# A change to a kernel

A Trainium2 kernel in raw Bass. Each change is traced through the code before it is run; then its result is given, and at the end why.

## The inputs

From the reference program:

~~~python
D_MODEL = 1024
BATCH = 1
SEQ = 256
DEPTH = 2
DEC_BATCH = 8
DEC_SEQ = 1
PAST_LEN = 2048
PAGE_SIZE = 128
N_MIXERS = 2
N_RWKV = (DEPTH + 1) // 2
N_MLA = DEPTH // 2
RW_HEAD = 64
RW_HEADS = D_MODEL // RW_HEAD
RW_DECAY_LORA = 64
RW_AAA_LORA = 64
RW_MV_LORA = 32
RW_GATE_LORA = 128
RW_GN_EPS = 64e-5
MLA_HEADS = 16
MLA_Q_LORA = 384
MLA_KV_LORA = 256
MLA_NOPE = 64
MLA_ROPE = 32
MLA_V = 64
MLA_SCALE = (MLA_NOPE + MLA_ROPE) ** -0.5
ROPE_THETA = 10000.0
Q_BLOCK = 128
PEER_HEADS = 8
PEER_N_KEYS = 128
PEER_N_EXPERTS = PEER_N_KEYS * PEER_N_KEYS
PEER_TOPK = 16
PEER_D_KEY = 256
PEER_BLOCK = 128
NORM_EPS = 1e-6
kernel_name = 'rwkv7_mla_peer_hybrid_step'
F32 = jnp.float32
~~~

The reference program's inputs, by name, type and shape:

~~~text
x_prompt: float32 [1, 256, 1024]
x_sample: float32 [8, 1, 1024]
cache_ckv: float32 [1, 160, 128, 256]
cache_kpe: float32 [1, 160, 128, 32]
page_table: int32 [8, 16]
state_wkv: float32 [1, 8, 16, 64, 64]
state_shift: float32 [1, 8, 1024]
norm_mix: float32 [2, 1024]
norm_ffn: float32 [2, 1024]
rw_mu: float32 [1, 6, 1024]
rw_w_in: float32 [1, 3, 1024, 1024]
rw_w0: float32 [1, 1024]
rw_w1: float32 [1, 1024, 64]
rw_w2: float32 [1, 64, 1024]
rw_a0: float32 [1, 1024]
rw_a1: float32 [1, 1024, 64]
rw_a2: float32 [1, 64, 1024]
rw_v0: float32 [0, 1024]
rw_v1: float32 [0, 1024, 32]
rw_v2: float32 [0, 32, 1024]
rw_g1: float32 [1, 1024, 128]
rw_g2: float32 [1, 128, 1024]
rw_k_k: float32 [1, 1024]
rw_k_a: float32 [1, 1024]
rw_r_k: float32 [1, 16, 64]
rw_ln_w: float32 [1, 1024]
rw_ln_b: float32 [1, 1024]
rw_w_out: float32 [1, 1024, 1024]
mla_w_in: float32 [1, 1024, 672]
mla_q_norm: float32 [1, 384]
mla_kv_norm: float32 [1, 256]
mla_w_qb: float32 [1, 384, 1536]
mla_w_kvb: float32 [1, 256, 2048]
mla_qn_nope: float32 [1, 64]
mla_qn_rope: float32 [1, 32]
mla_kn_nope: float32 [1, 64]
mla_kn_rope: float32 [1, 32]
mla_w_out: float32 [1, 1024, 1024]
peer_w_q: float32 [2, 1024, 2048]
peer_sub_keys: float32 [2, 2, 128, 128]
peer_u: float32 [2, 16384, 1024]
peer_v: float32 [2, 16384, 1024]
~~~

## The kernel

This version passes the check below. Parts that the changes do not touch are left out, as marked.

~~~python
from contextlib import ExitStack
import numpy as np
import concourse.bass as bass
from concourse import mybir
F32 = mybir.dt.float32
F32R = mybir.dt.float32r
F16 = mybir.dt.float16
I32 = mybir.dt.int32
U32 = mybir.dt.uint32
ALU = mybir.AluOpType
ACT = mybir.ActivationFunctionType
AX = mybir.AxisListType
P = 128
D = 1024
DC = D // P
NP_ = 256
# ... lines 17 to 19 left out
CH = 64
# ... lines 21 to 52 left out
HALF = P // 2
# ... lines 54 to 139 left out
    def next(self, sem, k=1):
        v = self.n.get(id(sem), 0) + k
        self.n[id(sem)] = v
        self.eng.wait_ge(sem, v)
# ... lines 144 to 147 left out
def build(nc, x_t, shift_t, vecs, consts, wmasks, rope, wstream, sub_keys, mla_w, page_table, cache_t, cache_n,
          state, y_out, ckv_out, kpe_out, wkv_p_out, shift_out, wkv_s_out):
    ctx = ExitStack()
    with ctx:
        def sb(name, cols, dt=F32):
            return ctx.enter_context(nc.sbuf_tensor(name, [P, cols], dt))
        def sem(name):
            return ctx.enter_context(nc.semaphore(name))
# ... lines 156 to 177 left out
        ps = ctx.enter_context(nc.psum_tensor("ps", [P, 8, 512], F32))
# ... lines 179 to 212 left out
        Rb = A(DC * NP_, DC, NP_)
# ... lines 214 to 228 left out
        Kb = over(xx, DC * NP_, DC, NP_)
# ... lines 230 to 234 left out
        q4 = lambda a: a.rearrange("p (q n) -> p q n", q=4)
        par = [slice(0, CH), slice(CH, P)]
# ... lines 237 to 250 left out
        LT, MTm, ArkT, ArbT, NTa, NTb, Xs, XTs = ([a[:, i * 256:(i + 1) * 256] for a in (flat[0], more[0])]
                                                  for i in range(8))
        Zs = [a[:, 0:256] for a in (flat[1], more[1])]
        RHS, BKrow, nWU = ([a[:, 256 + i * 512:256 + (i + 1) * 512] for a in (flat[1], more[1])] for i in range(3))
        Vrow = [a[:, 1792:2048].rearrange("p (j h v) -> p j h v", j=2, h=2) for a in (flat[1], more[1])]
        NTl = [[NTa[x], NTb[x]] for x in range(2)]
# ... lines 257 to 260 left out
        def halves(name, cols, at):
            assert at + cols <= ARENA
            return nc.alloc_sbuf_tensor_at(name, [P, cols], F32R, offset=arena_at + 4 * at)
# ... lines 264 to 284 left out
        S = A(2 * 16 * P, 2, 16, P)
# ... lines 286 to 294 left out
        abu = A(2 * 2 * P).bitcast(U32).rearrange("p (i two n) -> p i two n", i=2, two=2)
# ... lines 296 to 299 left out
        key_of = lambda i, k: i16f[:, i].rearrange("p (h two) k -> p h two k", two=2)[:, :, k, :
# ... lines 301 to 359 left out
        SS = A(NPG, PAGES, HEADS)
        small = A(10 * P, 10, P)
        accT = A(2 * P, 2, NS, HEADS)
        cnew = A(2 * P, 2, NS, HEADS)
        PRf = rs8.rearrange("p c t -> p (c t)")
        PRW = NPAGE * HEADS
        cpN = [flat_of(x)[:, i * KVL:(i + 1) * KVL] for x in (qn, kn) for i in range(8)]
        qbd = rsb[:, 0:NS * 4 * HEADS].rearrange("p (b n) -> p b n", b=NS)
        acc_rows = rsb[0:2 * HEADS, NS * 4 * HEADS:NS * 4 * HEADS + KVL]
        fold = rsb[0:2 * HEADS, NS * 4 * HEADS + KVL:NS * 4 * HEADS + KVL + HEADS]
        assert FIXED + NS * 4 * HEADS + KVL + HEADS <= FIXED + 3 * T
        uk_hi, uk_lo = halves("uk_hi", 2 * KQ, sqb_at), halves("uk_lo", 2 * KQ, XN_AT)
        v_hi = halves("v_hi", NHI * KVL, ukT_at)
        v_lo = [halves(f"v_lo{i}", 8 * KVL, rows_at + i * N3) for i in range(2)]
        p_both = halves("p_both", 2 * NPAGE * 2 * HEADS, qm_at)
        assert 2 * KQ <= N3 and NHI * KVL <= DC * KVL
        pg_hi, pg_lo = halves("pg_hi", 4 * KVL, o_at), halves("pg_lo", 4 * KVL, o_at + 4 * KVL)
        uk_half = [a[:, :].rearrange("p (c n) -> p c n", c=2) for a in (uk_hi, uk_lo)]
        key_cols = [a[:, :, HEADS:HEADS + D] for a in uk_half]
        query_cols = [[a[:, :, s * (HEADS + D):s * (HEADS + D) + HEADS] for a in uk_half] for s in range(2)]
        window = lambda req, t: slice(req % 2 * HEADS + t * THIRD, req % 2 * HEADS + min((t + 1) * THIRD, D + HEADS))
        score_at = lambda req: (2, D - 2 * THIRD) if req % 2 else (0, 0)
        key_at = lambda req: 0 if req % 2 else HEADS
        late = lambda n: n >= PAGES - NHI
        upper_row = lambda n: (uk_hi if late(n) else v_hi)[:, n % NHI * KVL:(n % NHI + 1) * KVL]
        lower_row = lambda n: v_lo[n % NSLOT // 8][:, n % 8 * KVL:(n % 8 + 1) * KVL]
        p_pair = [p_both[:, i * NPAGE * 2 * HEADS:(i + 1) * NPAGE * 2 * HEADS].rearrange("p (g n) -> p g n", g=NPAGE)
                  for i in range(2)]
        pg_half = [a[:, :].rearrange("p (g c n) -> p g c n", g=4, c=2) for a in (pg_hi, pg_lo)]
        ptab = ctx.enter_context(nc.sbuf_tensor("ptab", [1, PAGES], I32))
        consts_in = sem("consts_in")
        more_in = sem("more_in")
        slot_in = [sem(f"slot_in{i}") for i in range(RING)]
        tile_used = sem("tile_used")
        bank_free = [sem(f"bank_free{i}") for i in range(8)]
        for_act = sem("for_act")
        for_dve = sem("for_dve")
        dve_step = sem("dve_step")
        act_step = sem("act_step")
        sq_ready = sem("sq_ready")
        rsq_in = sem("rsq_in")
        rsq_out = sem("rsq_out")
        xn_ready = sem("xn_ready")
        mix_ready = sem("mix_ready")
        lora_ready = sem("lora_ready")
        stat_ready = sem("stat_ready")
        root_ready = sem("root_ready")
        proj_copied = sem("proj_copied")
        smp_ready = sem("smp_ready")
        smp_rows = sem("smp_rows")
        smp_out = sem("smp_out")
        smp_back = sem("smp_back")
        st_in = [sem(f"st_in{i}") for i in range(2)]
        st_done = sem("st_done")
        st_step = sem("st_step")
        st_kk = sem("st_kk")
        st_sum = sem("st_sum")
        st_rr = sem("st_rr")
        st_out = sem("st_out")
        ysm_out = sem("ysm_out")
        ysm_back = sem("ysm_back")
        ysm_T = sem("ysm_T")
        ld_scaled = sem("ld_scaled")
        cum_ready = sem("cum_ready")
# ... lines 424 to 430 stand in the diff
        x_ready = [sem(f"x_ready{x}") for x in range(2)]
        xt_ready = [sem(f"xt_ready{x}") for x in range(2)]
        rhs_ready = [sem(f"rhs_ready{x}") for x in range(2)]
        nwu_ready = [sem(f"nwu_ready{x}") for x in range(2)]
        ab_ready = sem("ab_ready")
        pair_done = sem("pair_done")
        state_ready = sem("state_ready")
        y_ready = sem("y_ready")
        yg_ready = sem("yg_ready")
        cen_ready = sem("cen_ready")
        sqc_ready = sem("sqc_ready")
        x_added = sem("x_added")
        xn_part = sem("xn_part")
        out_made = sem("out_made")
        sum_done = sem("sum_done")
        q_copied = sem("q_copied")
        s_copied = sem("s_copied")
        sel_ready = sem("sel_ready")
        oh_used = sem("oh_used")
        oh2_made = sem("oh2_made")
        oh2g_made = sem("oh2g_made")
        ohlow_made = sem("ohlow_made")
        low_ready = sem("low_ready")
        xhi_ready = sem("xhi_ready")
        hi_ready = sem("hi_ready")
        lo_ready = sem("lo_ready")
        xlo_ready = sem("xlo_ready")
        part_used = sem("part_used")
        skb_in = sem("skb_in")
        hhi_ready = sem("hhi_ready")
        h_ready = sem("h_ready")
        shift_sent = sem("shift_sent")
        wkv_sent = sem("wkv_sent")
        lat_sent = sem("lat_sent")
        y_sent = sem("y_sent")
        pr_exp = sem("pr_exp")
        gate_in = sem("gate_in")
        gate_exp = sem("gate_exp")
        smp_decay = sem("smp_decay")
        mla_in = sem("mla_in")
        kp_ready = sem("kp_ready")
        lat_ready = sem("lat_ready")
        heads_ready = sem("heads_ready")
        qm_ready = sem("qm_ready")
        neg_ready = sem("neg_ready")
        p_ready = sem("p_ready")
        pt_ready = sem("pt_ready")
        o_ready = sem("o_ready")
        oT_copied = sem("oT_copied")
        qs_ready = sem("qs_ready")
        qp_ready = sem("qp_ready")
        page_in = [sem(f"page_in{i}") for i in range(4)]
        kp_in = [sem(f"kp_in{i}") for i in range(3)]
        kp_used = sem("kp_used")
        vhi_ready = sem("vhi_ready")
        vlo_ready = sem("vlo_ready")
        pp_ready = sem("pp_ready")
        sqp_ready = sem("sqp_ready")
        sqp_used = sem("sqp_used")
        m1_ready = sem("m1_ready")
        dg_ready = sem("dg_ready")
        pr_in = sem("pr_in")
        natp_in = [sem(f"natp_in{i}") for i in range(NSLOT)]
        ukhi_ready = sem("ukhi_ready")
        uk_ready = sem("uk_ready")
# ... lines 496 to 512 left out
        def page(eng, stream, at, dst, signal, rows=slice(0, P), cols=slice(0, KVL)):
            phys = eng.value_load(ptab[0:1, bass.ds(at, 1)], min_val=0, max_val=POOL - 1)
            eng.dma_start(dst, stream[bass.ds(phys, 1), rows, cols].rearrange("o p n -> (o p) n")).then_inc(signal, 16)
        @block.sync
        def _(sp):
# ... lines 518 to 526 left out
            def load(n, at, it=0, step=0):
# ... lines 528 to 530 left out
                src = wstream[at, :, :] if step == 0 else \
                    wstream[bass.ds(it * (2 * step) + at, 1), :, :].rearrange("o p n -> (o p) n")
                sp.dma_start(ring[:, s * D:(s + 1) * D], src).then_inc(slot_in[s], 16)
            def pairs(n, at):
                with sp.Fori(0, 6) as it:
                    for k in range(2 * RING):
                        load(n + k, at + 4 * (k // 2) + k % 2, it, 2 * RING)
                for k in range(12 * RING, 12 * RING + 2):
                    load(n + k, at + 4 * (k // 2) + k % 2)
            def experts(first):
                for half in range(2):
                    n, at = first + HALF * half, first + P * half
                    for k in range(2):
                        load(n + k, at + k)
                    pairs(n + 2, at + 2)
                for half in range(2):
                    n, at = first + P + HALF * half, first + P * half
                    pairs(n, at + 4)
                    for k in range(HALF - 2, HALF):
                        load(n + k, at + P - HALF + k)
# ... lines 551 to 582 left out
            def own(ins):
                steps[0] += 1
                ins.then_inc(st_step, 1)
                pool.wait_ge(st_step, steps[0])
# ... lines 587 to 664 left out
        def _(pe):
            w = Seen(pe)
            taken = [0] * 8
            def take(b, n=1):
                if taken[b]:
                    pe.wait_ge(bank_free[b], taken[b])
                taken[b] += n
# ... lines 672 to 674 left out
            def mm(out, lhsT, rhs, start=True, stop=True, **kw):
                return nc.tensor.matmul(out, lhsT, rhs, start=start, stop=stop, **kw)
# ... lines 677 to 719 left out
            def peer(layer):
# ... lines 721 to 723 left out
                for g in range(16 + 1):
# ... lines 725 to 732 left out
                    if g >= 1:
# ... lines 734 to 739 left out
                        last.then_inc(for_act, 1)
# ... lines 741 to 744 left out
                last.then_inc(for_act, 1)
# ... lines 746 to 807 left out
                        hidden(LEAD_U + g * GROUP_U + k)
                    hidden(LEAD_U + g * GROUP_U + GROUP_U - 1)
                marks["done", layer] = list(taken)
                for n in range(4):
                    outputs(n)
                with pe.Fori(0, 8) as it:
                    for n in range(4, 19):
                        outputs(n, it)
                for n in range(124, P):
                    outputs(n)
            pe.wait_ge(consts_in, 16 * 3)
            row_norm()
            take(0)
            wt = tile(TILES["k"])
            for c in range(DC):
                w.next(mix_ready)
                last = mm(ps[:, 0, 0:T], wt[:, c, :], mix[0][:, c, :], c == 0, c == DC - 1)
            last.then_inc(tile_used, 1)
            w.next(xn_ready)
            project(TILES["k"] + 1, 7, mix[0], banks=(1, 2, 3, 0))
            for m, (name, rows) in enumerate([("w1", 64), ("a1", 64), ("g1", 128)]):
                w.next(mix_ready)
                project(TILES[name], 1, mix[(1 + m) % 3], banks=(m,), rows=rows)
            for name, src, rows in [("w2", lw, 64), ("a2", la, 64), ("g2", lg, 128)]:
                w.next(lora_ready)
                wt = tile(TILES[name])
                for o in range(DC):
                    take(o % 4)
                    last = mm(ps[:, o % 4, 0:T], wt[0:rows, o, :], src[0:rows, :])
                    last.then_inc(tile_used if o == DC - 1 else for_act, 1)
            pe.wait_ge(more_in, 16 * 5)
            w.next(stat_ready)
            head_sums(tmp_t, 4)
            w.next(mix_ready)
            project(TILES["r"], 6, mix[1])
            head_spread(rs_rw)
            project(TILES["r"] + 6, 2, mix[1], banks=(2, 3))
            w.next(mix_ready)
            project(TILES["v"], 5, mix[2])
            def sample_rows(js):
                w.next(smp_ready)
                for j in js:
                    for half in range(2):
                        b = 4 + (2 * j + half) % 4
                        take(b)
                        for c in range(4):
                            last = turn(ps[0:NS, b, c * P:(c + 1) * P], smp[:, j, half * 4 + c, :])
                        last.then_inc(for_act, 1)
            sample_rows((0, 1, 4, 5))
            project(TILES["v"] + 5, 3, mix[2], banks=(1, 2, 3))
            w.next(stat_ready)
            group_sums(bon_t, DC, C("bd64"))
            sample_rows((2, 3))
            w.next(ops_ready)
            acc = dict(start=False, stop=True, skip_group_check=True)
            eye = [C("ident")[par[f], f * CH:(f + 1) * CH] for f in range(2)]
            eye4 = [eye[f].unsqueeze(1).broadcast_to([CH, 4, CH]) for f in range(2)]
            def chunk_products(c):
                take(0)
                for i, src in enumerate([v_t, Kb]):
                    for j in range(2):
                        last = turn(ps[:, 0, (2 * i + j) * P:(2 * i + j + 1) * P], src[:, c, j * P:(j + 1) * P])
                last.then_inc(for_act, 1)
                take(1)
# ... lines 872 to 881 stand in the diff
                                cols = slice((2 * j + f) * CH, (2 * j + f + 1) * CH)
                                for h in range(2):
                                    last = mm(ps[par[f], bank0 + h, (2 * i + j) * CH:(2 * i + j + 1) * CH],
                                              stat[par[h], c, cols], moving[par[h], c, cols])
                    last.then_inc(for_dve, 1)
            def begin(x):
                w.next(rows_act)
                w.next(ab_ready)
                take(x)
                for q in range(4):
                    for f in range(2):
                        last = mm(ps[par[f], x, q * CH:(q + 1) * CH], q4(MTm[x])[par[f], q, :],
                                  Vrow[x][par[f], q % 2, q // 2, :])
                last.then_inc(for_act, 1)
                take(6 + x)
                take(2 + x)
                w.next(nt_ready[x])
                for f in range(2):
                    mm(ps[par[f], 2 + x, 0:256], eye[f], eye4[f], stop=True, skip_group_check=True)
                for f in range(2):
                    last = nc.tensor.matmul(ps[par[f], 2 + x, 0:256], eye[f], NTl[x][0][par[f], :], **acc)
                last.then_inc(for_act, 1)
                for f in range(2):
                    mm(ps[par[f], 6 + x, 0:256], eye[f], eye4[f], stop=True, skip_group_check=True)
                for q in range(4):
                    for f in range(2):
                        last = nc.tensor.matmul(ps[par[f], 6 + x, q * CH:(q + 1) * CH], q4(NTl[x][0])[par[f], q, :],
                                                eye[f], **acc)
                last.then_inc(for_dve, 1)
            def level_z(x, lev):
                w.next(nt_ready[x])
                w.next(x_ready[x])
                take(4 + x)
                for q in range(4):
                    for f in range(2):
                        last = mm(ps[par[f], 4 + x, q * CH:(q + 1) * CH], q4(NTl[x][lev % 2])[par[f], q, :],
                                  q4(Xs[x])[par[f], q, :])
                last.then_inc(for_act, 1)
            def level_x(x, lev):
                w.next(z_ready[x])
                w.next(xt_ready[x])
                if lev < 5:
                    for q in range(4):
                        for f in range(2):
                            last = nc.tensor.matmul(ps[par[f], 6 + x, q * CH:(q + 1) * CH],
                                                    q4(XTs[x])[par[f], q, :], q4(Zs[x])[par[f], q, :], **acc)
                    last.then_inc(for_dve, 1)
                for q in range(4):
                    for f in range(2):
                        last = nc.tensor.matmul(ps[par[f], 2 + x, q * CH:(q + 1) * CH],
                                                q4(Zs[x])[par[f], q, :], q4(XTs[x])[par[f], q, :], **acc)
                last.then_inc(for_act, 1)
            def solve(x):
                w.next(xt_ready[x])
                w.next(rhs_ready[x])
                take(x)
                for q in range(4):
                    for f in range(2):
# ... lines 940 to 968 stand in the diff
                for x in range(2):
                    chunk_products(c + x)
                for x in range(2):
                    begin(x)
                for lev in range(1, 6):
                    for x in range(2):
                        level_z(x, lev)
                    for x in range(2):
                        level_x(x, lev)
                for x in range(2):
                    solve(x)
                for x in range(2):
                    chunk_maps(x)
            w.next(pair_done, DC)
            def new_state(cc):
                w.next(state_ready)
                take(3)
                for c in range(DC):
                    for pr in par:
                        last = mm(ps[pr, 3, c * 64:(c + 1) * 64], ETi[pr, c, cc, :], Pst[cc - 1][pr, c, :])
                last.then_inc(for_dve, 1)
            def read_state(cc, part):
                if part[0] == 0:
                    take(cc - 1)
                for c in part:
                    for pr in par:
                        last = mm(ps[pr, cc - 1, c * 64:(c + 1) * 64], Pst[cc - 1][pr, c, :],
                                  Rb[pr, c, cc * 64:cc * 64 + 64])
                if part[-1] == DC - 1:
                    last.then_inc(for_dve, 1)
            new_state(1)
            read_state(1, range(DC // 2))
            new_state(2)
            read_state(1, range(DC // 2, DC))
            new_state(3)
            w.next(ysm_back, 16)
            take(4)
            for c in range(DC):
                last = turn(ps[:, 4, c * NS:(c + 1) * NS], y_row[:, c * P:(c + 1) * P], NS)
            last.then_inc(for_dve, 1)
            read_state(2, range(DC))
            read_state(3, range(DC))
            w.next(stat_ready)
            group_sums(y_t, DC, C("bd64"))
            take(0)
            for c in range(DC):
                w.next(sqc_ready)
                last = mm(ps[0:HEADS, 0, 0:T], C("to_head")[:, c * HEADS:(c + 1) * HEADS], tmp_t[:, c, :], c == 0, c == DC - 1)
            last.then_inc(for_dve, 1)
            def spread(c):
                take(4 + c % 4)
                mm(ps[:, 4 + c % 4, 0:T], C("of_head", D)[0:HEADS, c * P:(c + 1) * P], rs_rw).then_inc(for_dve, 1)
            w.next(root_ready)
            for c in range(4):
                spread(c)
            take(0)
            for o in range(1, 4):
                take(o)
            wts = [tile(TILES["rw_out"] + o) for o in range(4)]
            for c in range(DC):
                w.next(yg_ready)
                for o in range(4):
                    last = mm(ps[:, o, 0:T], wts[o][:, c, :], y_t[:, c, :], c == 0, c == DC - 1)
# ... lines 1032 to 1089 left out
            for c in range(DC):
# ... lines 1091 to 1093 left out
                last.then_inc(for_act, 1)
# ... lines 1095 to 1100 left out
            for j in range(2):
                for half in range(2):
# ... lines 1103 to 1107 left out
                    last.then_inc(for_act, 1)
# ... lines 1109 to 1241 left out
            for j in range(2):
                for half in range(2):
# ... lines 1244 to 1248 left out
                    last.then_inc(for_act, 1)
# ... lines 1250 to 1269 left out
        def _(dve):
# ... lines 1271 to 1273 left out
            def own(ins):
                steps[0] += 1
                ins.then_inc(dve_step, 1)
                dve.wait_ge(dve_step, steps[0])
            def tell(*sems):
                for s in sems:
                    dve.sem_inc(s, 1)
            def tt(out, a, b, op):
                return v.tensor_tensor(out, a, b, op)
# ... lines 1283 to 1385 left out
                def take(i, k):
                    return v.tensor_reduce(sel[:, i, k, :], eqs[k].rearrange("p h (a b) -> p (h a) b", a=TOPK), AX.X,
                                           ALU.add)
# ... lines 1389 to 1541 left out
            row_root()
            dve.wait_ge(more_in, 16 * 5)
            for c in range(DC):
                own(norm_chunk("norm_mix0", c))
                v.tensor_scalar(xx[:, c, 0:1], xn[:, c, 0:1], -1.0, None, ALU.mult)
                tt(xx[:, c, NP_:T], shift_sb[:, c, :], xn[:, c, NP_:T], ALU.subtract)
                own(tt(xx[:, c, 1:NP_], xn[:, c, 0:NP_ - 1], xn[:, c, 1:NP_], ALU.subtract))
                mixed(0, 2, c).then_inc(mix_ready, 1)
            tell(xn_ready)
            w.next(xn_ready)
            users = [TILES["k"] + 8, TILES["w1"] + 1, TILES["a1"] + 1]
            for m, mu in enumerate([1, 4, 5, 0, 3]):
                if m >= 2:
                    dve.wait_ge(tile_used, users[m - 2])
                for c in range(DC):
                    last = mixed(m + 1, mu, c)
                last.then_inc(mix_ready, 1)
            w.next(proj_copied)
            own(tt(kk_t, k_t, vb("k_k"), ALU.mult))
            tt(tmp_t, kk_t, kk_t, ALU.mult).then_inc(stat_ready, 1)
            w.next(proj_copied)
            own(v.tensor_scalar(ld_t, ld_t, -float(np.exp(-0.5)), None, ALU.mult))
            tell(ld_scaled)
            src = ld_t[:, :, 0:NP_]
            for lev in range(6):
                n = 1 << lev
                dst = cum[lev % 2]
                s4 = src.rearrange("p c (g t) -> p c g t", t=CH)
                d4 = dst.rearrange("p c (g t) -> p c g t", t=CH)
                v.tensor_copy(d4[:, :, :, 0:n], s4[:, :, :, 0:n])
                own(tt(d4[:, :, :, n:CH], s4[:, :, :, n:CH], s4[:, :, :, 0:CH - n], ALU.add))
                src = dst
            own(tt(Kb, cum[1], ld_t[:, :, 0:NP_], ALU.subtract))
            tell(cum_ready)
            w.next(proj_copied)
            own(v.scalar_tensor_tensor(bon_t, a_t, -1.0, vb("k_a"), ALU.add, ALU.mult))
            own(v.scalar_tensor_tensor(k_t, bon_t, 1.0, k_t, ALU.add, ALU.mult))
            head_roots(rs_rw, lambda rs, x: v.tensor_scalar(rs, x, 1e-24, None, ALU.max),
                       lambda c, x: tt(kk_t[:, c, :], kk_t[:, c, :], x, ALU.mult), 4)
            own(tt(a_t, a_t, kk_t, ALU.mult))
            w.next(e_ready)
            own(v.tensor_copy(lam, Rb.rearrange("p c (g t) -> p c g t", t=CH)[:, :, :, CH - 1]))
            tt(Kb, Kb, kk_t[:, :, 0:NP_], ALU.mult)
            dve.wait_ge(tile_used, TILES["g1"] + 1)
            own(tt(kb, Bb, k_t[:, :, 0:NP_], ALU.mult))
            own(tt(Bb, Bb, a_t[:, :, 0:NP_], ALU.mult))
            w.next(proj_copied)
            for j, src in ((0, r_t), (1, k_t), (4, a_t)):
                last = v.tensor_copy(smp[:, j, :, :], src[:, :, NP_:T])
            own(last)
            w.next(smp_decay)
            tell(smp_ready)
            tt(Rb, Rb, r_t[:, :, 0:NP_], ALU.mult)
            own(tt(bon_t, r_t, k_t, ALU.mult))
            own(tt(bon_t, bon_t, vb("r_k"), ALU.mult))
            tell(stat_ready)
            w.next(proj_copied)
            for j, src in ((2, v_t), (3, kk_t)):
                last = v.tensor_copy(smp[:, j, :, :], src[:, :, NP_:T])
            own(last)
            tell(smp_ready, ops_ready)
            take_sums(DC, lambda i: tt(bon_t[:, i, :], ps[:, i, 0:T], v_t[:, i, :], ALU.mult))
            def mask(m):
                return wm[:, m, :].unsqueeze(1).broadcast_to([P, 4, CH])
            def mask2(m):
# ... lines 1607 to 1623 stand in the diff
                tell(ab_ready, bank_free[4], bank_free[5])
            def level_x(x, lev):
                w.next(for_dve)
                own(v.tensor_copy(Xs[x], ps[:, 6 + x, 0:256]))
                tell(x_ready[x])
                if lev == 4:
                    tell(bank_free[6 + x])
                if lev + 2 < 6:
# ... lines 1632 to 1646 stand in the diff
                        dve.wait_ge(smp_out, 48)
                    chunk_rows(x)
                for lev in range(5):
                    for x in range(2):
                        level_x(x, lev)
                    if lev == 1:
                        sample_sums(c)
                sample_sums(c + 1)
                for x in range(2):
                    chunk_maps(c + x)
            lamb = lambda cc, rows=slice(0, P): lam[rows, :, cc].unsqueeze(2).broadcast_to([rows.stop - rows.start, DC, 64])
            half_of = lambda b: ps[:, b, :].rearrange("p (c v) -> p c v", c=DC)
            def new_state(cc):
                w.next(for_dve)
                own(tt(Pst[cc], half_of(3), Hk[:, :, cc, :], ALU.add))
                tell(bank_free[3])
                tt(Pst[cc], Pst[cc], lamb(cc), ALU.mult).then_inc(state_ready, 1)
            def read_state(cc):
                cols = slice(cc * 64, cc * 64 + 64)
                w.next(for_dve)
                own(tt(y_t[:, :, cols], half_of(cc - 1), y_t[:, :, cols], ALU.add))
                tell(bank_free[cc - 1])
            tt(Pst[0], Hk[:, :, 0, :], lamb(0), ALU.mult).then_inc(state_ready, 1)
            new_state(1)
            new_state(2)
            read_state(1)
            new_state(3)
            w.next(for_dve)
            own(v.tensor_copy(y_t[:, :, NP_:T], ps[:, 4, 0:DC * NS].rearrange("p (c b) -> p c b", c=DC)))
            tell(bank_free[4])
            read_state(2)
            read_state(3)
            tell(stat_ready)
            for c in range(DC):
                w.next(for_dve)
                own(v.scalar_tensor_tensor(y_t[:, c, :], ps[:, c, 0:T], -1.0 / 64, y_t[:, c, :], ALU.mult, ALU.add))
                tell(cen_ready, bank_free[c])
            w.next(for_dve)
            own(v.tensor_scalar(rs_rw, ps[0:HEADS, 0, 0:T], 1.0 / 64, GN_EPS, ALU.mult, ALU.add))
            tell(bank_free[0])
            root(rs_rw)
            tell(root_ready)
            for c in range(DC):
                y_c = y_t[:, c, :]
                w.next(for_dve)
                own(v.scalar_tensor_tensor(y_c, y_c, V("ln_w", c), ps[:, 4 + c % 4, 0:T], ALU.mult, ALU.mult))
                tell(bank_free[4 + c % 4])
                own(v.scalar_tensor_tensor(y_c, y_c, V("ln_b", c), bon_t[:, c, :], ALU.add, ALU.add))
                tt(y_c, y_c, g_t[:, c, :], ALU.mult).then_inc(yg_ready, 1)
            residual(TILES["rw_out"])
            peer(0)
            row_norm("norm_mix1")
            def mean_of(i, n):
                w.next(for_dve)
                own(v.tensor_scalar(rsb[:, i * T:(i + 1) * T], ps[:, 4 + i, 0:T], 1.0 / n, EPS, ALU.mult, ALU.add))
                tell(bank_free[4 + i])
            mean_of(0, QL)
            root(rsb[:, 0:T])
            for c in range(3):
                last = v.scalar_tensor_tensor(cq[:, c, :], cq[:, c, :], V("q_norm", c), rsb[:, 0:T], ALU.mult, ALU.mult)
            last.then_inc(lat_ready, 1)
            mean_of(1, KVL)
            mean_of(2, ROPE)
            root(rsb[:, T:3 * T])
# ... lines 1711 to 1784 left out
            def page_sums(n):
# ... lines 1786 to 1788 left out
                b, at = score_at(req)
# ... lines 1790 to 1792 left out
                own(v.tensor_copy(SN[:, n, 0:HEADS], ps[:, b0 + b, at:at + HEADS]))
# ... lines 1794 to 1939 left out
        def _(act):
            w = Seen(act)
            steps = [0]
            def own(ins):
                steps[0] += 1
                ins.then_inc(act_step, 1)
                act.wait_ge(act_step, steps[0])
            def fn(out, in_, func=ACT.Copy, **kw):
                return nc.scalar.activation(out, in_, func, **kw)
            def tell(*sems):
                for s in sems:
                    act.sem_inc(s, 1)
# ... lines 1952 to 1960 left out
            def peer(layer):
# ... lines 1962 to 1977 left out
                for g in range(17):
# ... lines 1979 to 1983 left out
                    if g >= 1:
                        w.next(for_act)
# ... lines 1986 to 1990 left out
                w.next(for_act)
# ... lines 1992 to 2046 left out
                    if g == NGROUP - 1:
                        last = 4 + (NSETS - 1) % 4
                        act.wait_ge(bank_free[last], done[last])
                        for m in range(WHI):
                            hidden_upper(m)
                    gelu(n)
                    upper(n + WHI)
                for n in range(5):
                    upper(P + n + WHI)
                    hidden_upper(n + WHI)
                act.wait_ge(part_used, p0 + P - LEAD_U)
                with act.Fori(0, 8) as it:
                    for n in range(5, 20):
                        upper(P + n + WHI, it)
                        hidden_upper(n + WHI, it)
            act.wait_ge(consts_in, 16 * 3)
            row_norm(True)
            def sample_rows(js):
                for j in js:
                    for half in range(2):
                        b = 4 + (2 * j + half) % 4
                        at = (j % 2) * D + half * 512
                        w.next(for_act)
                        own(fn(rows_sb[j // 2][:, at:at + 512], ps[0:NS, b, :]))
                        tell(smp_rows, bank_free[b])
            def copies(name, dst, lo, hi):
                for o in range(lo, hi):
                    act.wait_ge(tile_used, TILES[name] + o + 1)
                    own(fn(dst[:, o, :], ps[:, o % 4, 0:T]))
                    tell(bank_free[o % 4])
            copies("k", k_t, 0, 8)
            tell(proj_copied)
            for m, (name, dst, f, rows) in enumerate([("w1", lw, ACT.Tanh, 64), ("a1", la, ACT.Copy, 64),
                                                      ("g1", lg, ACT.Sigmoid, 128)]):
                act.wait_ge(tile_used, TILES[name] + 1)
                own(fn(dst[0:rows, :], ps[0:rows, m, 0:T], f))
                tell(lora_ready, bank_free[m])
            for name, dst in (("w2", ld_t), ("a2", a_t), ("g2", g_t)):
                for o in range(DC):
                    if o == DC - 1:
                        act.wait_ge(tile_used, TILES[name] + 1)
                    else:
                        w.next(for_act)
                    src = ps[:, o % 4, 0:T]
                    if name == "g2":
                        own(fn(dst[:, o, :], src))
                    else:
                        own(fn(dst[:, o, :], src, ACT.Sigmoid, bias=V("w0" if name == "w2" else "a0", o)))
                    tell(bank_free[o % 4])
                if name != "g2":
                    tell(proj_copied)
            copies("r", r_t, 0, 3)
            root(rs_rw)
            copies("r", r_t, 3, 6)
            w.next(ld_scaled)
            fn(smp[:, 5, :, :], ld_t[:, :, NP_:T], ACT.Exp).then_inc(smp_decay, 1)
            w.next(cum_ready)
            fn(Rb, cum[1], ACT.Exp)
            fn(Kb, Kb, ACT.Exp)
            fn(Bb, cum[1], ACT.Exp, scale=-1.0).then_inc(e_ready, 1)
            copies("r", r_t, 6, 8)
            tell(proj_copied)
            copies("v", v_t, 0, 5)
            sample_rows((0, 1, 4, 5))
# ... lines 2111 to 2122 stand in the diff
                tell(z_ready[x], bank_free[4 + x])
            def level_x(x, lev):
                w.next(for_act)
                own(fn(XTs[x], ps[:, 2 + x, 0:256]))
                tell(xt_ready[x])
                if lev == 5:
                    tell(bank_free[2 + x])
            def begin(x):
                w.next(for_act)
                own(fn(q4(RHS[x])[:, :, 64:128], q4(ps[:, x, 0:256])))
                tell(rhs_ready[x], bank_free[x])
                level_x(x, 0)
            def solve(x):
                w.next(for_act)
                own(fn(nWU[x], ps[:, x, :], ACT.Copy, scale=-1.0))
                tell(nwu_ready[x], bank_free[x])
            for c in range(0, DC, 2):
# ... lines 2140 to 2146 stand in the diff
                    for x in range(2):
                        level_z(x)
                    for x in range(2):
                        level_x(x, lev)
                for x in range(2):
                    solve(x)
            for c in range(DC):
                w.next(cen_ready)
                fn(tmp_t[:, c, :], y_t[:, c, :], ACT.Square).then_inc(sqc_ready, 1)
            root(rs_rw)
            act.wait_ge(shift_sent, 16)
            peer(0)
            row_norm()
            for o in range(6):
                act.wait_ge(tile_used, TILES["mla_in"] + o + 1)
                dst = cq[:, o, :] if o < 3 else ckv[:, o - 3, :] if o < 5 else kp
                own(fn(dst, ps[:, o % 4, 0:T]))
                tell(bank_free[o % 4])
                fn(sqb[:, o, :], dst, ACT.Square).then_inc(sq_ready, 1)
                if o == 3:
                    root(rsb[:, 0:T])
            root(rsb[:, T:3 * T])
            for o in range(12):
                act.wait_ge(tile_used, TILES["qb"] + o + 1)
                b = (o + 2) % 4
                dst = qn[:, o, :] if o < 8 else qr[:, o - 8, :]
                own(fn(dst, ps[:, b, 0:T]))
                tell(bank_free[b])
                if o < 8:
                    fn(sqb[:, o, :], dst, ACT.Square).then_inc(sq_ready, 1)
                else:
                    fn(o_t[:, o - 8, :], dst, ACT.Square).then_inc(sq_ready, 1)
            for o in range(DC):
                w.next(for_act)
                own(fn(kn[:, o, :], ps[:, o % 4, 0:T]))
                tell(bank_free[o % 4])
                if o == 0:
                    root(rs_mla)
                fn(sqb[:, o, :], kn[:, o, :], ACT.Square).then_inc(stat_ready, 1)
            root(rs8[:, 0:4, :])
            for j in range(2):
                for half in range(2):
                    w.next(for_act)
                    own(fn(vr[:, j, half * 512:(half + 1) * 512], ps[:, 2 * j + half, :]))
                    tell(bank_free[2 * j + half])
                    if j + half == 0:
                        root(rs_key)
            fn(key_cols[0], w_uk).then_inc(ukhi_ready, 1)
            def page_upper(n):
                act.wait_ge(page_in[n % 4], 16 * (n // 4 + 1))
                fn(pg_half[0][:, n % 4], cpT[n % 4][:, 0:2, :]).then_inc(pghi_ready, 1)
            def squares(n):
                b = 3 * (n % 2)
                w.next(keys_made)
                act.wait_ge(sqp_used, n + 1)
                own(fn(sqp[n % 2], ps[:, b:b + 3, 0:THIRD], ACT.Square))
                tell(sqp_ready, bank_free[b])
            def upper_value(n):
                act.wait_ge(natp_in[n % NSLOT], 16 * (n // NSLOT + 1))
                if n >= NHI and not late(n):
                    act.wait_ge(natp_used, n + 1 - NHI)
                fn(upper_row(n), cpN[n % NSLOT]).then_inc(vhi_ready, 1)
            def head_probs(h):
                s = h % 2
# ... lines 2211 to 2244 left out
            for j in range(2):
                for half in range(2):
                    w.next(for_act)
# ... lines 2248 to 2340 left out
~~~

## The check

Each version is built for the chip and then run in the instruction-level simulator with its race detector on. The run must end, and the outputs must be finite and agree with the reference within bounds. A version can fail by a data race, a semaphore race, a deadlock, NaN or inf, wrong values, a read of memory that it has not written, or a refusal by the build. The simulator fills memory that was never written with NaN and refuses most reads of bytes that still belong to an earlier tile.

## Change 1, to the kernel above

~~~diff
--- before.py
+++ after.py
@@ -424,7 +424,7 @@
         e_ready = sem("e_ready")
         ops_ready = sem("ops_ready")
         rows_act = sem("rows_act")
-        rows_dve = sem("rows_dve")
+        bk_ready = sem("bk_ready")
         nt_ready = [sem(f"nt_ready{x}") for x in range(2)]
         lt_ready = sem("lt_ready")
         z_ready = [sem(f"z_ready{x}") for x in range(2)]
@@ -872,10 +872,10 @@
                 for i, src in enumerate([Bb, kb]):
                     for j in range(2):
                         last = turn(ps[:, 1, (2 * i + j) * P:(2 * i + j + 1) * P], src[:, c, j * P:(j + 1) * P])
-                last.then_inc(for_dve, 1)
-                for bank0, moving in ((2, Kb), (4, Rb)):
-                    take(bank0)
-                    take(bank0 + 1)
+                last.then_inc(for_act, 1)
+                for bank0, moving, readers in ((2, Kb, 2), (4, Rb, 1)):
+                    take(bank0, readers)
+                    take(bank0 + 1, readers)
                     for i, stat in enumerate([Bb, kb]):
                         for j in range(2):
                             for f in range(2):
@@ -940,29 +940,30 @@
                         last = mm(ps[par[f], x, q * P:(q + 1) * P], q4(XTs[x])[par[f], q, :], q4(RHS[x])[par[f], q, :])
                 last.then_inc(for_act, 1)
             def chunk_maps(x):
-                w.next(rows_dve)
+                w.next(bk_ready)
                 w.next(nwu_ready[x])
-                take(4)
-                take(5)
+                b = 4 + 2 * x
+                take(b)
+                take(b + 1)
                 BK = BKrow[x].rearrange("p (i j h k) -> p i j h k", i=2, j=2, h=2)
                 four = [(h, f) for f in range(2) for h in range(2)]
                 for j in range(2):
                     at = lambda part: slice(part * P + j * CH, part * P + (j + 1) * CH)
                     for h, f in four:
-                        mm(ps[par[h], 4 + f, at(0)], q4(nWU[x])[par[f], 2 * h + j, 0:64],
+                        mm(ps[par[h], b + f, at(0)], q4(nWU[x])[par[f], 2 * h + j, 0:64],
                            q4(ArbT[x])[par[f], 2 * h + j, :])
                     for h, f in four:
-                        mm(ps[par[h], 4 + f, at(1)], Vrow[x][par[f], j, h, :], q4(ArkT[x])[par[f], 2 * h + j, :],
+                        mm(ps[par[h], b + f, at(1)], Vrow[x][par[f], j, h, :], q4(ArkT[x])[par[f], 2 * h + j, :],
                            True, False)
                     for h, f in four:
-                        mm(ps[par[h], 4 + f, at(1)], q4(nWU[x])[par[f], 2 * h + j, 64:128],
+                        mm(ps[par[h], b + f, at(1)], q4(nWU[x])[par[f], 2 * h + j, 64:128],
                            q4(ArbT[x])[par[f], 2 * h + j, :], False, True)
                     for h, f in four:
-                        mm(ps[par[h], 4 + f, at(2)], q4(nWU[x])[par[f], 2 * h + j, 0:64], BK[par[f], 0, j, h, :])
+                        mm(ps[par[h], b + f, at(2)], q4(nWU[x])[par[f], 2 * h + j, 0:64], BK[par[f], 0, j, h, :])
                     for h, f in four:
-                        mm(ps[par[h], 4 + f, at(3)], BK[par[f], 1, j, h, :], Vrow[x][par[f], j, h, :], True, False)
+                        mm(ps[par[h], b + f, at(3)], BK[par[f], 1, j, h, :], Vrow[x][par[f], j, h, :], True, False)
                     for h, f in four:
-                        last = mm(ps[par[h], 4 + f, at(3)], BK[par[f], 0, j, h, :],
+                        last = mm(ps[par[h], b + f, at(3)], BK[par[f], 0, j, h, :],
                                   q4(nWU[x])[par[f], 2 * h + j, 64:128], False, True)
                 last.then_inc(for_dve, 1)
             for c in range(0, DC, 2):
@@ -1607,17 +1608,12 @@
                 return wm[:, m, :].unsqueeze(1).unsqueeze(1).broadcast_to([P, 2, 2, CH])
             def chunk_rows(x):
                 w.next(for_dve)
-                own(v.tensor_copy(BKrow[x], ps[:, 1, :]))
-                tell(rows_dve, bank_free[1])
-                w.next(for_dve)
-                two = lambda a: a.rearrange("p (h n) -> p h n", h=2)
-                own(v.tensor_copy(two(LT[x]), ps[:, 2:4, 0:P]))
                 hj = lambda a: a.rearrange("p (h j n) -> p h j n", h=2, j=2)
                 hp = lambda a: a.rearrange("p h (j n) -> p h j n", j=2)
-                tt(q4(NTl[x][0]), q4(LT[x]), mask(2), ALU.mult).then_inc(nt_ready[x], 1)
-                own(tt(hj(MTm[x]), hp(ps[:, 2:4, P:2 * P]), mask2(0), ALU.mult))
-                tell(bank_free[2], bank_free[3])
-                tt(q4(NTl[x][1]), q4(LT[x]), mask(3), ALU.mult).then_inc(nt_ready[x], 1)
+                tt(hj(NTl[x][0]), hp(ps[:, 2:4, 0:P]), mask2(2), ALU.mult).then_inc(nt_ready[x], 1)
+                tt(hj(MTm[x]), hp(ps[:, 2:4, P:2 * P]), mask2(0), ALU.mult)
+                own(tt(hj(NTl[x][1]), hp(ps[:, 2:4, 0:P]), mask2(3), ALU.mult))
+                tell(nt_ready[x], bank_free[2], bank_free[3])
                 w.next(for_dve)
                 own(tt(hj(ArbT[x]), hp(ps[:, 4:6, 0:P]), mask2(1), ALU.mult))
                 own(tt(hj(ArkT[x]), hp(ps[:, 4:6, P:2 * P]), mask2(1), ALU.mult))
@@ -1632,15 +1628,16 @@
                     tt(q4(NTl[x][lev % 2]), q4(LT[x]), mask(2 + lev + 2), ALU.mult).then_inc(nt_ready[x], 1)
             def chunk_maps(c):
                 w.next(for_dve)
+                b = 4 + 2 * (c % 2)
                 chunks = lambda a: a.rearrange("p (j f t) -> p f j t", j=2, f=2)
-                part = lambda i: ps[:, 4:6, i * P:(i + 1) * P].rearrange("p f (j t) -> p f j t", j=2)
+                part = lambda i: ps[:, b:b + 2, i * P:(i + 1) * P].rearrange("p f (j t) -> p f j t", j=2)
                 blocks = lambda a: a.rearrange("p (j f) k -> p f j k", f=2)
                 own(tt(chunks(Rb[:, c, :]), part(0), chunks(Rb[:, c, :]), ALU.add))
                 own(v.tensor_copy(chunks(y_t[:, c, 0:NP_]), part(1)))
                 own(tt(blocks(ETi[:, c]), part(2),
                        C("stack")[:, 0:64].unsqueeze(1).unsqueeze(1).broadcast_to([P, 2, 2, 64]), ALU.add))
                 own(v.tensor_copy(blocks(Hk[:, c]), part(3)))
-                tell(bank_free[4], bank_free[5], pair_done)
+                tell(bank_free[b], bank_free[b + 1], pair_done)
             for c in range(0, DC, 2):
                 for x in range(2):
                     if c + x == 1:
@@ -2111,12 +2108,18 @@
             copies("v", v_t, 5, 8)
             tell(proj_copied)
             sample_rows((2, 3))
-            def chunk_rows(x):
+            def chunk_rows(x, g):
                 w.next(for_act)
                 rows = ps[:, 0, :].rearrange("p (i j h n) -> p i j h n", i=2, j=2, h=2)
                 own(fn(Vrow[x], rows[:, 0]))
                 own(fn(RHS[x].rearrange("p (h j n) -> p j h n", h=2, j=2)[:, :, :, 0:64], rows[:, 1]))
                 tell(rows_act, bank_free[0])
+                w.next(for_act)
+                own(fn(BKrow[x], ps[:, 1, :]))
+                tell(bk_ready, bank_free[1])
+                act.wait_ge(nt_ready[x], 6 * g + 2)
+                own(fn(LT[x].rearrange("p (h n) -> p h n", h=2), ps[:, 2:4, 0:P]))
+                tell(bank_free[2], bank_free[3])
             def level_z(x):
                 w.next(for_act)
                 own(fn(Zs[x], ps[:, 4 + x, 0:256]))
@@ -2140,7 +2143,7 @@
                 for x in range(2):
                     if c + x == 1:
                         act.wait_ge(smp_out, 48)
-                    chunk_rows(x)
+                    chunk_rows(x, c // 2)
                 for x in range(2):
                     begin(x)
                 for lev in range(1, 6):
~~~

### Trace

**Step 1, inventory.**
- Semaphores: `rows_dve` becomes `bk_ready`.
- PE `chunk_products`: bank 1 now signals `for_act`. Banks 2 and 3 are taken with 2 readers, banks 4 and 5 with 1.
- PE `chunk_maps`: waits `bk_ready` and uses banks `b = 4 + 2 * x` and `b + 1`.
- DVE `chunk_rows`: the BKrow and LT copies are gone. NTl[x][0], MTm and NTl[x][1] come straight from PSUM banks 2 and 3. MTm loses its `own`; the second NTl write gains one, and its `nt_ready` moves to `tell`.
- DVE `chunk_maps`: banks `4 + 2 * (c % 2)` and the next.
- ACT `chunk_rows(x, g)`: copies BKrow from bank 1, waits `nt_ready[x]` at `6 * g + 2`, copies LT from banks 2 and 3, and frees both.

**Step 2, counts of `for_act` and `for_dve`.** Per chunk, PE raises `for_act` for bank 0, `for_act` for bank 1, `for_dve` for banks 2/3, and `for_dve` for banks 4/5. ACT `chunk_rows` takes `for_act` twice; DVE takes `for_dve` twice. `begin` raises `for_act` twice and `for_dve` once. ACT `begin` has one wait plus one in `level_x(x, 0)`, and DVE `level_x` at lev 0 takes the other. The streams agree, in order, for every group.

**Step 3, the constant in `act.wait_ge(nt_ready[x], 6 * g + 2)`.** DVE adds 1 at NTl[x][0] and 1 in `tell(nt_ready[x], ...)`. Its `level_x` adds 1 while `lev + 2 < 6`, that is lev 0 to 3. That is 6 a group. At g=0 the wait is 2, at g=1 it is 8, at g=3 it is 20; each is reached at the tell after `own` of the second NTl write. Could a later increment meet it instead? The next one comes from DVE `level_x`, behind a `for_dve` that PE raises only after ACT frees banks 2/3 (step 4). No other increment can meet it. PE's waits, 6g+1 in `begin` and 6g+2 at level 1, keep their meaning.

**Step 4, LT is now written by ACT and read by DVE.** The read is `tt(q4(NTl[x][lev % 2]), q4(LT[x]), mask(...))` in `level_x`, whose only wait is `for_dve`. Is the ACT write ordered before it? ACT does `own(fn(LT...))`, then `tell(bank_free[2], bank_free[3])`. In `begin(0)`, `take(2)` waits for the full `taken[2]`, which holds 2 for each of the two `chunk_products` calls, so both ACT frees are needed. `begin(1)` does the same on bank 3. Only after that take come the matmuls ending in `for_dve`. The chain ACT → PE → DVE holds for both x. In reverse, DVE's last LT read (lev 3) precedes its next group's NTl writes, and ACT waits for those through `nt_ready`. This is ordered both ways.

**Step 5, banks 2 and 3 have two readers.** Do ACT and DVE read a bank together? The Trainium skill's PSUM page calls even two simultaneous reads of one bank and quadrant by different engines a collision. DVE reads `ps[:, 2:4, ...]` three times, and the third is owned. The Vector queue is strict FIFO, so completion of the third covers the first two. ACT reads only after `nt_ready` 6g+2, so they never overlap. PE's second `chunk_products` has `take(2, 2)` waiting for both increments, so it cannot overwrite early. The `bank_free[2]` wait is always for the total issued so far, so which reader arrived first cannot matter. After `begin`, one `take(2+x)` matches ACT's single free at lev 5.

**Step 6, BKrow by ACT.** ACT waits its second `for_act`, reads bank 1, and owns the copy before `tell(bk_ready, bank_free[1])`. PE `take(1)` counts 1 and one free arrives. PE `chunk_maps` waits `bk_ready` 1, 2 in the first group and 7, 8 in the last; ACT tells in the same x order. Could ACT overwrite BKrow[x] while PE's previous `chunk_maps` reads it? Matmuls complete in program order, and the new `for_act` sits on a matmul after those reads, so it cannot. In the first group, x=1 lies in `more[1]`; ACT has `act.wait_ge(smp_out, 48)` before `chunk_rows(1, 0)`, just as DVE has. For x=0, PE's products follow `w.next(ops_ready)`, so DVE work before that tell is covered; the DVE work printed after it, `take_sums`, touches `bon_t`, `v_t` and PSUM. The definitions of `flat` and `more`, and the body of `sample_sums`, are left out.

**Step 7, MTm without `own`.** PE reads MTm in `begin` after `ab_ready`, told after several later owned Vector operations. FIFO completion puts MTm before them. NTl[x][0] had no `own` before either; its increment is attached to the instruction. Nothing in DVE `chunk_rows` reads MTm or NTl afterwards.

**Step 8, shapes and operands.** `hj(NTl[x][0])` is [P,2,2,64], `hp(ps[:, 2:4, 0:P])` is [P,2,2,64], and `mask2` gives [P,2,2,CH]. Index q = 2h + j matches the old flat order. There is one PSUM input and one SBUF input, both from partition 0, which is legal. The ACT copy into `"p (h n)"` takes [P,2,128] from `ps[:, 2:4, 0:P]`, and BKrow is 512 wide from one bank. No GpSimd operand is in PSUM.

**Step 9, `chunk_maps` in banks 6 and 7.** For x=1, PE takes 6 and 7. Bank 6 was taken once in `begin(0)`, bank 7 in `begin(1)`; the last writes there are PE `level_x` lev 4. DVE copies them in its fifth `level_x` (lev 4) and frees `6 + x`. PE then waits for those frees. DVE computes c % 2 = x since c is even, reads `ps[:, b:b + 2]`, and frees b and b+1 once. Next group `begin` takes 6 and 7 behind those frees. For x=0, banks 4 and 5 last held `level_z`, freed by ACT. Per group, takes and frees of 6 are 2 and 2.

**Step 10, accumulation bits in the moved banks.** Within `at(1)` the four starts go to distinct pairs of bank `b + f` and half `par[h]`, then four accumulations follow before any other start there. `at(3)` is the same. Row halves `par[f]` write different banks, so row tiles do not share one. In the next `begin`, the start matmuls over `eye[f]` clear and rewrite columns 0 to 255 before the accumulating ones. Nothing depends on older contents.

**Step 11, a cycle?** ACT in `chunk_rows(0)` waits for DVE's NTl; DVE waits for PE's banks 2/3; PE got there after bank 1, whose previous free is already given. PE's second product waits for ACT's frees of banks 0 and 1 and both readers' frees of 2/3, none of which needs the second product. ACT's wait on `smp_out` follows its own `sample_rows((2, 3))`. Banks 4 and 5 for the first product of a later group wait on DVE `chunk_maps(0)` of the prior group, already signalled by PE, and for the second product on DVE `chunk_rows(0)`, which does not need the second product. No cycle closes. After the loop, `w.next(pair_done, DC)` still gets 8 tells, and later waits use the adjusted `taken`.

**Step 12, weighing.** No fault was found. The riskiest new access is DVE's read of ACT-written LT; it is closed by `take(2 + x)` in `begin` together with the readers count of 2. What remains is unseen aliasing of `flat` and `more`, and any unseen use of the removed name. The forecast is a pass.

Verdict before the run: it passes the check (chance of passing: 88 in 100).

### Result

The version passed the check. It also gave the right result on a Trainium2 chip.

## Why change 1 passed

A near version failed with a data race:

~~~text
PsumBankConflict: PSUM bank conflict (core 0): Activation READ(ps) and the earlier DVE READ(ps) both use PSUM bank 2, partitions 0-31, and nothing orders them: the earlier instruction is DVE instruction #134 and engine Activation is only synchronized with DVE instructions through #131.
Prior Instruction I-24322 : DVE TensorTensor out=[dt.float32@arena_set+13952:[[45092, 128], [1, 256]]] in=[dt.float32@ps_set+1024:[[4096, 128], [512, 2], [1, 128]], dt.float32@arena_set+27584:[[45092, 128], [0, 2], [0, 2], [1, 64]]] op=AluOpType.mult  update:S[dve_step]++1
[cut]
~~~

From that version to this one (the hunks that bear on the fault; one other is left out):

~~~diff
--- before.py
+++ after.py
@@ -874,5 +874,5 @@
                         last = turn(ps[:, 1, (2 * i + j) * P:(2 * i + j + 1) * P], src[:, c, j * P:(j + 1) * P])
                 last.then_inc(for_act, 1)
-                for bank0, moving, readers, made in ((2, Kb, 2, kb_made), (4, Rb, 1, for_dve)):
+                for bank0, moving, readers in ((2, Kb, 2), (4, Rb, 1)):
                     take(bank0, readers)
                     take(bank0 + 1, readers)
@@ -884,5 +884,5 @@
                                     last = mm(ps[par[f], bank0 + h, (2 * i + j) * CH:(2 * i + j + 1) * CH],
                                               stat[par[h], c, cols], moving[par[h], c, cols])
-                    last.then_inc(made, 1)
+                    last.then_inc(for_dve, 1)
             def begin(x):
                 w.next(rows_act)
@@ -1608,5 +1608,5 @@
                 return wm[:, m, :].unsqueeze(1).unsqueeze(1).broadcast_to([P, 2, 2, CH])
             def chunk_rows(x):
-                w.next(kb_made)
+                w.next(for_dve)
                 hj = lambda a: a.rearrange("p (h j n) -> p h j n", h=2, j=2)
                 hp = lambda a: a.rearrange("p h (j n) -> p h j n", j=2)
@@ -2109,5 +2109,5 @@
             tell(proj_copied)
             sample_rows((2, 3))
-            def chunk_rows(x):
+            def chunk_rows(x, g):
                 w.next(for_act)
                 rows = ps[:, 0, :].rearrange("p (i j h n) -> p i j h n", i=2, j=2, h=2)
@@ -2118,5 +2118,5 @@
                 own(fn(BKrow[x], ps[:, 1, :]))
                 tell(bk_ready, bank_free[1])
-                w.next(kb_made)
+                act.wait_ge(nt_ready[x], 6 * g + 2)
                 own(fn(LT[x].rearrange("p (h n) -> p h n", h=2), ps[:, 2:4, 0:P]))
                 tell(bank_free[2], bank_free[3])
@@ -2144,5 +2144,5 @@
                     if c + x == 1:
                         act.wait_ge(smp_out, 48)
-                    chunk_rows(x)
+                    chunk_rows(x, c // 2)
                 for x in range(2):
                     begin(x)
~~~

The risk is two engines reading PSUM banks 2 and 3. DVE `chunk_rows` reads `ps[:, 2:4, ...]` three times, and ACT copies `ps[:, 2:4, 0:P]` into `LT[x]`.

In the near version both engines waited on `kb_made`, raised by the PE matmul, so nothing ordered one reader after the other. The message gives bank 2, ACT READ against DVE READ, with DVE #134 unordered. Its `ps_set+1024` input, the mask operand and `update:S[dve_step]++1` fit the owned `NTl[x][1]` product. The ACT side is likely the `LT[x]` copy.

This version puts `act.wait_ge(nt_ready[x], 6 * g + 2)` before that copy. The second increment of each group comes from `tell(nt_ready[x], bank_free[2], bank_free[3])`, after the `own` of the third read. DVE adds 2 in `chunk_rows` and 4 in `level_x`, so the waits are 2, 8, 14 and 20.

`take(bank0, readers)` with 2 readers makes PE wait for both frees, which also orders ACT's write of `LT[x]` before DVE's reads in `level_x`.

The deciding rule is in the message and on the Trainium skill's PSUM page: two engines may not access one bank and quadrant at once, reads included. By that page the near version could also go wrong on the chip; that is not run.

The trace in hindsight. The forecast was right. Step 5 decided it, with step 3's count of 6 increments a group: it asked whether DVE and ACT read banks 2 and 3 together and closed that with the owned third read and `nt_ready`. Step 12 ranked the `LT[x]` handoff as riskiest, while the near failure was the shared bank read that step 5 had closed. Step 6 left the definitions of `flat` and `more` and the body of `sample_sums` open, and step 12 left an unseen use of `rows_dve` open. The checker's pass settles both for the simulator and the build; the right result on the chip agrees.

To carry over. When a PSUM copy moves to another engine while the first still reads the same bank, check that one reader waits for the other's last completed read, not merely for the producer, and that the writer waits for both frees.
